# A change to a kernel

A Trainium2 kernel in raw Bass for eight cores. Each change is traced through the code before it is run; then its result is given, and at the end why.

## The inputs

From the reference program:

~~~python
D_MODEL = 1024
BATCH = 8
SEQ = 2048
DEPTH = 1
DEC_BATCH = 128
DEC_SEQ = 4
PAST_LEN = 16384
PAGE_SIZE = 128
N_META = 16
POOL_WINDOWS = (2, 4, 8, 16)
N_POOL_GROUPS = len(POOL_WINDOWS)
POOL_W = D_MODEL // 2
POOL_GC = POOL_W // N_POOL_GROUPS
POOL_BUF = max(POOL_WINDOWS) - 1
CONV_W = D_MODEL - POOL_W
CONV_HEADS = 4
CONV_K = 3
CONV_BUF = CONV_K - 1
MIX_W = POOL_W + CONV_W
IN_W = POOL_W + 3 * CONV_W
D_FF = 4 * D_MODEL
EPS = 1e-6
kernel_name = "hymba_pool_shortconv_decode_step"
def setup_inputs(seed: int = 0) -> dict:
    key = jax.random.key(seed)
    ks = jax.random.split(key, 16)
    f32 = jnp.float32
    n = lambda k, s, sc: jax.random.normal(k, s, f32) * sc
    return {
        "x_prompt": n(ks[0], (BATCH, SEQ, D_MODEL), 1.0),
        "x_sample": n(ks[1], (DEC_BATCH, DEC_SEQ, D_MODEL), 1.0),
        "state_pool": n(ks[2], (DEPTH, DEC_BATCH, POOL_BUF, POOL_W), 1.0),
        "state_conv": n(ks[3], (DEPTH, DEC_BATCH, CONV_BUF, CONV_W), 1.0),
        "meta_tokens": n(ks[4], (N_META, D_MODEL), 1.0),
        "norm1_g": 1.0 + n(ks[5], (DEPTH, D_MODEL), 0.05),
        "w_in": n(ks[6], (DEPTH, D_MODEL, IN_W), D_MODEL ** -0.5),
        "pool_w": n(ks[7], (DEPTH, N_POOL_GROUPS, POOL_GC, POOL_GC), POOL_GC ** -0.5),
        "pool_scale": 1.0 + n(ks[8], (DEPTH, POOL_W), 0.1),
        "conv_w": n(ks[9], (DEPTH, CONV_K, CONV_W), CONV_K ** -0.5),
        "w_out": n(ks[10], (DEPTH, MIX_W, D_MODEL), MIX_W ** -0.5),
        "norm2_g": 1.0 + n(ks[11], (DEPTH, D_MODEL), 0.05),
        "w1": n(ks[12], (DEPTH, D_MODEL, D_FF), D_MODEL ** -0.5),
        "w2": n(ks[13], (DEPTH, D_FF, D_MODEL), D_FF ** -0.5),
        "final_g": 1.0 + n(ks[14], (D_MODEL,), 0.05),
    }
~~~

## The kernel

This version passes the check below. Parts that the changes do not touch are left out, as marked.

~~~python
import contextlib
import numpy as np
import concourse.bass as bass
import concourse.mybir as mybir
from concourse.bass_utils import run_bass_kernel_spmd
F32 = mybir.dt.float32
BF16 = mybir.dt.bfloat16
U8 = mybir.dt.uint8
ALU = mybir.AluOpType
AF = mybir.ActivationFunctionType
N_CORES = 8
D = 1024
# ... lines 13 to 16 left out
NS = NSEQ_S * TS
# ... lines 18 to 20 left out
NG = len(PROMPT_COLS)
LAST = NG - 1
SKIP = tuple(NMETA if g == 0 else 0 for g in range(NG))
CSKIP = tuple(NMETA - 2 if g == 0 else 0 for g in range(NG))
SCOLS = tuple(NS if g == LAST else 0 for g in range(NG))
M_OUT = tuple(PROMPT_COLS[g] + SCOLS[g] for g in range(NG))
N_IN = tuple(SKIP[g] + M_OUT[g] for g in range(NG))
NB = max(N_IN)
H = 16
UL = H + max(PROMPT_COLS)
NBLK = 4
NSTEP = NBLK * NG
TM = M_OUT[LAST] // 2
UP7 = tuple(range(2, 19))
DOWN7 = tuple(range(1, 18))
DOWN8 = (0, 18)
DIFF3 = (2, 3, 4, 5, 6, 9, 14)
class Engine:
    def __init__(self, queue):
        self.queue = queue
        self.passed = {}
    def wait_ge(self, sem, count):
        if count > self.passed.get(id(sem), 0):
# ... lines 44 to 50 stand in the diff
        return nc.dram_tensor(name, list(shape), F32, kind="ExternalOutput").ap()
    xg = [din("x%d" % g, [4, 128, 1024] if g < 2 else [128, 8, N_IN[g]]) for g in range(NG)]
    cst_d = din("cst", [128, 40])
    sp_d = din("sp", [128, 4, 240])
    sc_d = din("sc", [128, 4, 32])
    win0_d = din("win0", [4, 128, 2, 4, 128])
    win_d = din("win", [3, 4, 128, 8, 128])
    pwt_d = din("pwt", [128, 4, 128])
    wout_d = din("wout", [2, 128, 4, 1024])
    w1_d = din("w1", [8, 128, 8, 512])
    w2_d = din("w2", [4, 4, 128, 8, 256])
    yg = [dout("y%d" % g, [4, 128, 2, M_OUT[g]] if g < LAST else [2, 2, 128, 4, TM]) for g in range(NG)]
    npp = dout("npp", [128, 4, 15])
# ... lines 64 to 70 stand in the diff
        if at is None:
            off = cur[0]
            cur[0] += (nbytes + 63) // 64 * 64
        else:
            off = at
        assert off + nbytes <= TOTAL, (off, nbytes)
        v = big[:, off:off + nbytes].bitcast(dt)
        if pattern:
            v = v.rearrange(pattern, **kw)
        return v
    X_OFF, X = [], []
# ... lines 82 to 100 left out
    WIN = [carve(8 * 512 * 2, BF16, "p (c k e) -> p c k e", c=4, k=8) for _ in range(4)]
    WOUT_OFF = cur[0]
    WOUT = carve(8 * 1024 * 2, BF16, "p (k e) -> p k e", k=8)
# ... lines 104 to 109 left out
    PT = [carve(UL * 4, F32) for _ in range(2)]
    R2_END = cur[0]
    MD_OFF = cur[0]
    MD = [carve(8 * NB * 2, BF16, "p (k n) -> p k n", k=8) for _ in range(2)]
    CV_OFF = cur[0]
    carve(4 * M_OUT[LAST] * 4, F32)
    CV0 = carve(2 * NB * 4, F32, "p (t n) -> p t n", t=2, at=CV_OFF)
    CV1 = carve(2 * NB * 4, F32, "p (t n) -> p t n", t=2, at=UBS_OFF)
    CVL = carve(4 * M_OUT[LAST] * 4, F32, "p (t n) -> p t n", t=4, at=CV_OFF)
    SQ_OFF = cur[0]
    SQ = [carve(2 * NB * 4, F32, "p (t n) -> p t n", t=2) for _ in range(2)]
    ACC = carve(2 * NB * 4, F32, "p (t n) -> p t n", t=2)
    HI_OFF = cur[0]
    HI = carve(NB * 2, BF16)
    LO = carve(NB * 2, BF16)
    RS = carve(NB * 4, F32)
    PWF = carve(512 * 4, F32, "p (g c) -> p g c", g=4, at=H2_OFF[4])
    PWS = carve(512 * 2, BF16, "p (g c) -> p g c", g=4, at=H2_OFF[4] + 2048)
    CT = carve(4 * NB * 4, F32, "p (c n) -> p c n", c=4, at=H2_OFF[2])
    STG = [carve(4096, F32, "p (k n) -> p k n", k=2, at=o) for o in [X_OFF[2] + 4096 * j for j in range(3)] + [X_OFF[3] + 8192]]
    U1 = carve(4 * UL * 4, F32, "p (c n) -> p c n", c=4, at=X_OFF[3])
# ... lines 131 to 137 stand in the diff
    assert A2_OFF[0] + 8 * NB * 2 <= R2_END and A2_OFF[0] >= R2 + 4 * UL * 4 + 4 * 304 * 4
    A2 = [carve(8 * NB * 2, BF16, "p (c n) -> p c n", c=8, at=o) for o in A2_OFF]
    MD1_OFF = MD_OFF + 8 * NB * 2
    WS1 = [{j: wtile(R2 + (3 * u + q) * 2048) for q, j in enumerate((1, 2, 4))} for u in range(2)]
    SPLIT = [carve(2 * 256 * 2, BF16, "p (k f) -> p k f", k=2, at=o) for o in (R2 + 16384, MD1_OFF + 6144)]
    WS2 = [{1: wtile(R2 + 12288), 2: wtile(R2 + 14336), 4: wtile(MD1_OFF)}, {1: wtile(MD1_OFF + 2048), 2: wtile(MD1_OFF + 4096)}]
    assert R2 + 16384 + 1024 <= A2_OFF[0] and MD1_OFF + 6144 + 1024 <= CV_OFF
    HALF = 4 * (NB // 2) * 2
    ASUM_OFF, XSUM_OFF, RT_OFF = CV_OFF, CV_OFF + 3 * HALF, CV_OFF + 6 * HALF
    RT = [carve(NB * 4, F32, at=RT_OFF + j * NB * 4) for j in range(4)]
    assert RT_OFF + 4 * NB * 4 <= cur[0]
    RB = [carve(2 * NB * 4, F32, "p (t n) -> p t n", t=2, at=MD1_OFF + i * 2 * NB * 4) for i in range(2)]
    S3L = [[wtile(R0 + (2 * layer + u) * 2048) for u in range(2)] for layer in range(2)]
    RBL = [carve(2 * NB * 4, F32, "p (t n) -> p t n", t=2, at=R0 + 8192 + i * 2 * NB * 4) for i in range(2)]
    SQL = [carve(2 * NB * 4, F32, "p (t n) -> p t n", t=2, at=H2_OFF[0] + i * 2 * NB * 4) for i in range(2)]
    ACCL = carve(2 * NB * 4, F32, "p (t n) -> p t n", t=2, at=H2_OFF[1])
    HIL, LOL = (carve(NB * 2, BF16, at=H2_OFF[1] + 2 * NB * 4 + i * NB * 2) for i in range(2))
    RSL = carve(NB * 4, F32, at=H2_OFF[1] + 2 * NB * 4 + 2 * NB * 2)
    assert 4 * NB * 4 <= 8 * N_IN[0] * 2 and 4 * NB * 4 <= 8 * N_IN[1] * 2
    HIN, LON = (carve(NB * 2, BF16, at=R0 + 8192 + i * NB * 2) for i in range(2))
    RSN = carve(NB * 4, F32, at=R0 + 8192 + 2 * NB * 2)
    def squares(v):
        n = M_OUT[v % 5]
        at = [H2_OFF[0], H2_OFF[0] + 2 * NB * 4, H2_OFF[1], H2_OFF[1] + 2 * NB * 4]
        if v == 11:
            at = [H2_OFF[2], at[2], H2_OFF[2] + 2 * NB * 4, at[3]]
        return [carve(2 * n * 4, F32, "p (t n) -> p t n", t=2, at=o) for o in at]
    TSQ = carve(2 * M_OUT[LAST] * 4, F32, "p (t n) -> p t n", t=2, at=RT_OFF)
    OUT = [carve(8 * TM * 4, F32, "p (k n) -> p k n", k=8, at=H2_OFF[2 + i]) for i in range(2)]
# ... lines 167 to 169 left out
    PSP = [psall[:, i * 1024:(i + 1) * 1024].rearrange("p (t n) -> p t n", t=2) for i in range(4)]
# ... lines 171 to 179 left out
    def ahalves(i):
        h = M_OUT[i % NG] // 2
        return [[A2[i % 2][:, 4 * k:4 * k + 4, c * h:(c + 1) * h] for c in range(2)] for k in range(2)]
    def sums_at(off, g):
        h = M_OUT[g] // 2
        return [carve(4 * h * 2, BF16, "p (k n) -> p k n", k=4, at=off + j * 4 * h * 2) for j in range(4 if g == LAST else 3)]
    def xsums(i):
        t = sums_at(XSUM_OFF, i % NG)
        return {1: t[0], 2: t[1], 4: t[2], 3: t[3] if i % NG == LAST else xhalves(i % NG)[0][1]}
    def asums(i):
        t = sums_at(ASUM_OFF, i % NG)
# ... lines 191 to 203 stand in the diff
    def stats(v):
        if v in (10, 11):
            return squares(v)[1:], squares(v)[0], HIN, LON, RSN
        return (SQ, ACC, HI, LO, RS) if v < 10 else (SQL, ACCL, HIL, LOL, RSL)
    def square_at(v, j):
        sq, acc, hi, lo, rs = stats(v)
        return acc if j == 0 else sq[j - 1] if v in (10, 11) else sq[j % 2]
    def four(kind, i):
        return [(kind, i, p) for p in range(4)]
    def two(kind, g):
        return [(kind, g, p) for p in range(2)]
# ... lines 215 to 218 left out
    for i in range(NSTEP - 3):
        ROUND += [("D", i, u) for u in range(2)] if i in DOWN7 else [("d", i, p) for p in DORDER[i]]
        ROUND += [("U", i + 2, u) for u in range(2)]
    ROUND += [("D", 17, u) for u in range(2)] + four("d", 18) + four("f", NSTEP - 1) + four("f", NSTEP)
# ... lines 223 to 225 left out
    for kind, g, p in ROUND:
# ... lines 227 to 242 left out
        elif kind == "f" and g in FPLACE:
# ... lines 244 to 249 left out
        reach[2 * q] = reach[2 * q + 1] = (TM if (kind, g) in (("f", NSTEP - 1), ("f", NSTEP)) else M_OUT[g % NG] if kind in "odf"
# ... lines 251 to 257 left out
    def downs(i):
        return 2 * sum(j < i for j in DOWN7)
# ... lines 260 to 278 left out
    def tail_pair(p):
        return PSP[(p + 1) % 2]
    def tail_squares(half, p):
        return (TSQ if p == 0 else SQL[p % 2])[:, :, half * TM:half * TM + TM]
    SQUARE_V = (0, 5, 76, 80)
    with contextlib.ExitStack() as st:
        def sem(name):
            return st.enter_context(nc.semaphore(name))
        cst_in, pwf_in, sp_in, sc_in = sem("cst_in"), sem("pwf_in"), sem("sp_in"), sem("sc_in")
        x_in = [[sem("x%d_%d_in" % (g, j)) for j in range(4)] if g < 2 else sem("x%d_in" % g) for g in range(NG)]
        win0_in = [sem("win0_%d_in" % j) for j in range(4)]
        win_in = [None] + [[sem("win%d_%d_in" % (q, c)) for c in range(4)] for q in range(1, 4)]
        wout_in = [sem("wout%d_in" % j) for j in range(2)]
        w1_in = [[sem("w1_%d_%d_in" % (i, h)) for h in range(2)] for i in range(2)]
        w2_in = [sem("w2_%d_in" % p) for p in range(4)]
        npp_out, nps_out, ncp_out, ncs_out, y_out = sem("npp_out"), sem("nps_out"), sem("ncp_out"), sem("ncs_out"), sem("y_out")
        ones_set, ones32_set, zero_set, psc_set = sem("ones_set"), sem("ones32_set"), sem("zero_set"), sem("psc_set")
        gained_v, gained_a, first_sq, first_sum = sem("gained_v"), sem("gained_a"), sem("first_sq"), sem("first_sum")
        cast_v, cast_a = sem("cast_v"), sem("cast_a")
        u_full, c_full, h_full, b_full, o_full = sem("u_full"), sem("c_full"), sem("h_full"), sem("b_full"), sem("o_full")
        f_full, d_full, t_full, stat_full, fold_full = sem("f_full"), sem("d_full"), sem("t_full"), sem("stat_full"), sem("fold_full")
        u_out_v, u_out_a, us_out, c_out_v, c_out_a, cs_out = sem("u_out_v"), sem("u_out_a"), sem("us_out"), sem("c_out_v"), sem("c_out_a"), sem("cs_out")
        u_taken = sem("u_taken")
        z_done, y_done, x_mixed, relu_done, x_added = sem("z_done"), sem("y_done"), sem("x_mixed"), sem("relu_done"), sem("x_added")
        squared_v, squared_a = sem("squared_v"), sem("squared_a")
        up_full, up_last_full, down_full, down_last_full = sem("up_full"), sem("up_last_full"), sem("down_full"), sem("down_last_full")
        down_added, down_last_added, taken, made = sem("down_added"), sem("down_last_added"), sem("taken"), sem("made")
        seeded = sem("seeded")
        rectified, raised = sem("rectified"), sem("raised")
        w1_sum, w1_diff, w2_sum, w2_diff = sem("w1_sum"), sem("w1_diff"), sem("w2_sum"), sem("w2_diff")
        x_sum, x_diff, a_sum = sem("x_sum"), sem("x_diff"), sem("a_sum")
        u_halo, scan0_done, scan_done, ws_kept, pool0_done, pool_done, spool = (sem("u_halo"), sem("scan0_done"), sem("scan_done"), sem("ws_kept"),
                                                                                 sem("pool0_done"), sem("pool_done"), sem("spool"))
        tap = [sem("tap%d" % c) for c in range(4)]
        stap = [sem("stap%d" % c) for c in range(4)]
        z_halo = [sem("z_halo%d" % c) for c in range(4)]
        pws_set, wout_folded = sem("pws_set"), sem("wout_folded")
        sq_done, sum_chain, hi_done, ln_done, rs_done, applied = sem("sq_done"), sem("sum_chain"), sem("hi_done"), sem("ln_done"), sem("rs_done"), sem("applied")
        t_added, t_sq, t_sum, t_gain_a, t_gain_p, t_ln, t_rs, t_scaled = (sem("t_added"), sem("t_sq"), sem("t_sum"), sem("t_gain_a"), sem("t_gain_p"),
                                                                          sem("t_ln"), sem("t_rs"), sem("t_scaled"))
# ... lines 319 to 322 left out
        def downed(n, j):
            return (down_last_full, n) if j == 4 else (down_full, 6 * (n - 1) + ORDER[j])
# ... lines 325 to 334 left out
        def w2_ready(b, u, j):
            return (w2_diff, 2 * b + u + 1) if j == 3 else (w2_sum, 3 * (2 * b + u) + (1, 2, 4).index(j) + 1)
        def x_ready(i, j):
            return (x_diff, sum(v <= i for v in DIFF3)) if j == 3 else (x_sum, 3 * (ups(i) // 2) + (2, 1, 4).index(j) + 1)
        def a_ready(i, j):
            return a_sum, 4 * (downs(i) // 2) + (3, 2, 1, 4).index(j) + 1
        def emptied(kind, g, p, first=0):
# ... lines 342 to 344 left out
            if kind == "D":
                return added(downs(g) + p + 1, {1: 4, 5: 3, 2: 2}[first])
# ... lines 347 to 359 left out
        def squared(i, p):
            at = relus(i) + p
            on_v = sum(relus(v // 4) + v % 4 <= at for v in SQUARE_V)
            return (squared_v, on_v) if 4 * i + p in SQUARE_V else (squared_a, at + 1 - on_v)
# ... lines 364 to 369 left out
        def _(queue):
# ... lines 371 to 422 left out
        def _(queue):
# ... lines 424 to 428 left out
            def warm(n):
                for _ in range(n):
                    queue.matmul(out=PSP[2][:, 1, 0:128], lhsT=ONES, rhs=ONES, start=True, stop=True)
            def gained(g, k):
                if g == 0:
                    e.wait_ge(gained_v, k + 1)
                elif k in (1, 4, 6, 7):
# ... lines 436 to 438 left out
            def first_stat(j):
                e.wait_ge(first_sum, j + 1)
                ins = queue.matmul(out=PSP[3][:, 0, 0:N_IN[0]], lhsT=ONES32, rhs=SQ4[j][:, 0, 0:N_IN[0]], start=(j == 0), stop=(j == 3))
                if j == 3:
                    ins.then_inc(stat_full, 1)
# ... lines 444 to 446 left out
            def u_step(g, j):
# ... lines 448 to 450 left out
                for c in range(4):
                    ps = claim("u", g, c // 2) if j == 0 and c % 2 == 0 else PSP[pair("u", g, c // 2)]
                    for k in (2 * j, 2 * j + 1):
                        gained(g, k)
                        ins = queue.matmul(out=ps[:, c % 2, 0:N_IN[g]], lhsT=WIN0K[:, k, c, :], rhs=H2[g][:, k, :], start=(k == 0), stop=(k == 7))
                    if j == 3 and c % 2 == 1:
                        ins.then_inc(u_full, 1)
# ... lines 458 to 467 left out
            def fold(q):
# ... lines 469 to 474 left out
                for t in range(2):
                    ins = queue.matmul(out=PSP[3][:, t, :], lhsT=PWS[:, q, :], rhs=WOUT[:, q, t * 512:(t + 1) * 512], start=True, stop=True)
                ins.then_inc(fold_full, 1)
            def in_proj(kind, g, p, full, fold_at=None, stat_at=None, sum_at=None):
# ... lines 479 to 481 left out
                ps = claim(kind, g, p)
                for t in range(2):
# ... lines 484 to 486 left out
                    for k in range(8):
# ... lines 488 to 493 left out
                        ins = queue.matmul(out=ps[:, t, 0:n], lhsT=WIN0K[:, k, c, :] if q == 0 else WIN[q][:, c, k, :], rhs=H2[g][:, k, skip:],
# ... lines 495 to 497 left out
                ins.then_inc(full, 1)
            def mixed_chunk(g, k):
# ... lines 500 to 503 left out
                elif k < 4:
# ... lines 505 to 514 left out
            def out_proj(g, p, stat_at=None):
                n, m = M_OUT[g], MD[g % 2]
                order = (4, 5, 6, 7, 0, 1, 2, 3) if g == 0 else (4, 5, 0, 1, 2, 3, 6, 7)
                ps = claim("o", g, p)
                parts = (order[:6], order[6:]) if p == 0 else (order,)
                for part in parts:
                    for t in range(2):
                        d = 2 * p + t
                        for k in part:
# ... lines 524 to 526 left out
                            ins = queue.matmul(out=ps[:, t, 0:n], lhsT=WOUT[:, k, d * 128:(d + 1) * 128], rhs=m[:, k, 0:n],
                                               start=(k == order[0]), stop=(k == order[7]))
                ins.then_inc(o_full, 1)
            def up(i, p, stat_at=None):
                b, g = divmod(i, NG)
                n, h = M_OUT[g], p // 2
                ps = claim("f", i, p)
                e.wait_ge(w1_in[b % 2][h], 16 * (b // 2 + 1))
                for t in range(2):
                    f = 2 * (p % 2) + t
                    for k in range(8):
# ... lines 538 to 541 left out
                        ins = queue.matmul(out=ps[:, t, 0:n], lhsT=W1H[b % 2][h][:, k, f * 128:(f + 1) * 128], rhs=H2[g][:, k, SKIP[g]:],
                                           start=(k == 0), stop=(k == 7))
                ins.then_inc(f_full, 1)
# ... lines 545 to 548 left out
            def product(kind, i, u, j, first, w, x, done):
                h, out = M_OUT[i % NG] // 2, bank(kind, i, u, first)
                if j == 4:
                    widen((kind, i, u, 1), x)
                for t in range(2):
                    for k in range(4):
                        ins = queue.matmul(out=out[:, t * h:(t + 1) * h], lhsT=rows(w, k)[:, t * 128:(t + 1) * 128], rhs=x[:, k, 0:h],
                                           start=(j == first != 2 and t + k == 0), stop=(t == 1 and k == 3), skip_group_check=True)
                ins.then_inc(done, 1)
            def up_head(i, u):
                b, x, n = i // NG, xhalves(i % NG), ups(i) + u
                w, xs = w1q(b, u), xsums(i)
# ... lines 561 to 564 left out
                product("U", i, u, 1, 1, [w[0][0]], x[0][0], up_full)
# ... lines 566 to 569 left out
                product("U", i, u, 5, 5, w1s(b, u, 1), xs[1], up_full)
            def up_body(i, u, between=None):
                b, x, n = i // NG, xhalves(i % NG), ups(i) + u
                w, xs = w1q(b, u), xsums(i)
# ... lines 574 to 576 left out
                product("U", i, u, 6, 1, w1s(b, u, 2), xs[2], up_full)
                product("U", i, u, 2, 2, [w[0][1]], x[1][0], up_full)
                if between is not None:
                    between()
                e.wait_ge(*w1_ready(b, u, 4))
                e.wait_ge(*took(n + 1, 5))
                product("U", i, u, 3, 5, w1s(b, u, 4), x[1][1], up_full)
                e.wait_ge(*w1_ready(b, u, 3))
                e.wait_ge(*x_ready(i, 3))
                e.wait_ge(*took(n + 1, 6))
                product("U", i, u, 7, 1, w1s(b, u, 3), xs[3], up_full)
            def up_last(i, u):
                b, n = i // NG, ups(i) + u
                e.wait_ge(*x_ready(i, 4))
                e.wait_ge(*built(n + 1, 22))
# ... lines 592 to 598 stand in the diff
                for before in BEFORE["D", i, u, 1]:
                    e.wait_ge(*emptied(*before))
                product("D", i, u, 1, 1, [w[0][0]], x[0][0], down_full)
                e.wait_ge(w2_in[2 + u], 16 * (b + 1))
                for before in BEFORE["D", i, u, 5]:
                    e.wait_ge(*emptied(*before))
                e.wait_ge(*w2_ready(b, u, 1))
                e.wait_ge(*a_ready(i, 1))
# ... lines 607 to 613 stand in the diff
                product("D", i, u, 6, 1, w2s(b, u, 2), xs[2], down_full)
                product("D", i, u, 2, 2, [w[0][1]], x[1][0], down_full)
                e.wait_ge(*w2_ready(b, u, 4))
                e.wait_ge(*added(n + 1, 5))
                product("D", i, u, 3, 5, w2s(b, u, 4), x[1][1], down_full)
                e.wait_ge(*w2_ready(b, u, 3))
                e.wait_ge(*a_ready(i, 3))
# ... lines 621 to 630 stand in the diff
                ps = claim("d", i, p)
                e.wait_ge(w2_in[p], 16 * (b + 1))
                for t in range(2):
                    for f in range(8):
# ... lines 635 to 641 stand in the diff
                ins.then_inc(d_full, 1)
            def tail_up(half, p):
                lo, h = half * TM, p // 2
                ps = claim("f", NSTEP - 1 + half, p)
                for t in range(2):
                    f = 2 * (p % 2) + t
                    for k in range(8):
                        ins = queue.matmul(out=ps[:, t, 0:TM], lhsT=W1H[1][h][:, k, f * 128:(f + 1) * 128], rhs=H2[LAST][:, k, lo:lo + TM],
                                           start=(k == 0), stop=(k == 7))
                ins.then_inc(f_full, 1)
            def tail_down(half, p, part=None):
                i = 4 * half + p
                if i < 2:
                    e.wait_ge(relu_done, relus(NSTEP) + (2, 4)[i])
                else:
                    e.wait_ge(t_added, i - 1)
                for t in range(2):
                    for f in range(8):
# ... lines 660 to 666 stand in the diff
                out = PSP[2][:, half, 0:TM]
                e.wait_ge(t_sum, (3, 4)[half])
                parts = (0, 2, 3) if half else (0,)
                for p in parts:
                    if p:
                        e.wait_ge(t_sq, 4 * half + p + 1)
                    for t in range(2):
                        ins = queue.matmul(out=out, lhsT=ONES32, rhs=tail_squares(half, p)[:, t, :], start=(p + t == 0), stop=(p == parts[-1] and t == 1))
                ins.then_inc(stat_full, 1)
            e.wait_ge(ones_set, 1)
            warm(90)
# ... lines 678 to 817 left out
        def pool0(e, queue, g):
            u, L = ubuf(g), H + PROMPT_COLS[g]
            u_there(e, g, 0)
            if g >= 2:
                e.wait_ge(o_full, 4 * (g - 2) + 4)
# ... lines 823 to 843 left out
        def free_a2(e, i, p):
# ... lines 845 to 852 left out
            elif i == 1:
                e.wait_ge(o_full, 20)
            else:
                before = min(i, NSTEP - 1) - 2
                if before in DOWN7:
                    e.wait_ge(down_last_full, downs(before + 1))
                else:
                    e.wait_ge(d_full, plain(before + 1))
        def rbuf(i, p):
            return (RB if i < 2 else RBL)[p % 2]
        def region_free(e):
            e.wait_ge(spool, 16)
            e.wait_ge(pool_done, 15)
            e.wait_ge(y_done, 10)
            for done in (npp_out, nps_out, ncp_out, ncs_out):
                e.wait_ge(done, 16)
        def weight_sum(queue, dst, w, s1, s2, j):
            (a11, a12), (a21, a22) = w
            p, q, op = {1: (a21, a22, ALU.add), 2: (s1, a11, ALU.subtract), 4: (a12, s2, ALU.subtract), 3: (a11, a21, ALU.subtract)}[j]
            return queue.tensor_tensor(out=dst, in0=p, in1=q, op=op)
        def sum_w2(e, queue, b, u, j):
            e.wait_ge(w2_in[u], 16 * (b + 1))
            e.wait_ge(w2_in[2 + u], 16 * (b + 1))
            if j == 3:
                e.wait_ge(*w2_ready(b, u, 1))
                if b == 0:
                    e.wait_ge(d_full, DORDER[0].index(2 + u) + 1)
                elif b == NBLK - 1:
                    e.wait_ge(up_last_full, ups(NG * b))
            else:
                if b:
                    e.wait_ge(down_last_full, downs(NG * b - 1) + u + 1)
                else:
                    region_free(e)
                    for v in range(4):
                        e.wait_ge(*squared(1, v))
                if j > 1:
# ... lines 890 to 898 stand in the diff
        @block.vector
        def _(queue):
            e = Engine(queue)
            def gain(g, k):
                e.wait_ge(cst_in, 16)
                e.wait_ge(x_in[g][k // 2], 16)
                queue.tensor_scalar(out=H2[g][:, k:k + 1, :], in0=X[g][:, k:k + 1, :], scalar1=g1T[:, k:k + 1], scalar2=None, op0=ALU.mult).then_inc(gained_v, 1)
            def halves(g, j, sq, after=0):
                n = N_IN[g]
                t = SQ4[j]
                e.wait_ge(first_sq, sq)
# ... lines 910 to 947 left out
            def z_out(g, p):
                c0, lo, n = 2 * p, (0 if g == 0 else H) + CSKIP[g], PROMPT_COLS[g] + SKIP[g] - CSKIP[g]
                ps = PSP[pair("h", g, p)]
# ... lines 951 to 957 left out
                ins = queue.tensor_tensor(out=z, in0=ps[:, :, 0:n], in1=y, op=ALU.mult)
                if SCOLS[g]:
                    zs = ZBS[:, c0:c0 + 2, 32:96]
                    e.wait_ge(cs_out, p + 1)
                    ins = queue.tensor_tensor(out=zs, in0=ps[:, :, n:n + NS], in1=zs, op=ALU.mult)
                ins.then_inc(z_done, 1)
# ... lines 964 to 989 left out
            def pool(g, c):
                w, L, i = POOL_WIN[c], H + PROMPT_COLS[g], 3 * g + c - 1
                e.wait_ge(scan_done, i + 1)
                if g >= 2:
                    e.wait_ge(o_full, 4 * (g - 2) + 4)
                queue.scalar_tensor_tensor(out=MD[g % 2][:, c, 0:L - H], in0=ubuf(g)[:, c, H:L], scalar=-float(w), in1=PT[i % 2][:, H:L],
                                           op0=ALU.mult, op1=ALU.add).then_inc(pool_done, 1)
            def spool0():
                e.wait_ge(us_out, 1)
                e.wait_ge(sp_in, 16)
                e.wait_ge(o_full, 12)
# ... lines 1001 to 1016 left out
            def y_out_pair(g, p):
# ... lines 1018 to 1023 left out
                if g >= 2:
                    e.wait_ge(o_full, 4 * (g - 2) + 4)
                queue.tensor_tensor(out=MD[g % 2][:, 4 + c0:6 + c0, 0:n], in0=PSP[pair("b", g, p)][:, :, 0:n], in1=cvbuf(g, p)[:, :, 0:n], op=ALU.mult).then_inc(y_done, 1)
            def add_mixed(g, p):
                x = xcols(g, 2 * p, 2 * p + 2)
                e.wait_ge(o_full, 4 * g + p + 1)
# ... lines 1030 to 1035 left out
            def apply(v, k):
# ... lines 1037 to 1040 left out
                elif v == 4:
                    e.wait_ge(fold_full, 4)
                elif 5 <= v < 10:
# ... lines 1044 to 1048 left out
            def sum_w1(b, u, j):
# ... lines 1050 to 1053 left out
                if j == 3:
# ... lines 1055 to 1057 left out
                    elif b == NBLK - 1:
# ... lines 1059 to 1064 left out
                weight_sum(queue, w1s(b, u, j)[0], w1q(b, u), WS1[u][1], WS1[u][2], j).then_inc(w1_diff if j == 3 else w1_sum, 1)
# ... lines 1066 to 1069 left out
            def sum_x(i, j):
# ... lines 1071 to 1076 left out
                elif g < 2:
# ... lines 1078 to 1080 left out
                elif j != 3:
                    e.wait_ge(*x_ready(i, 2))
                column_sum(xhalves(g), xsums(i), j).then_inc(x_diff if j == 3 else x_sum, 1)
            def sum_a(i, j):
                for p in range(4):
                    hidden(e, i, p)
                n = downs(i) // 2
                if j == 3:
                    e.wait_ge(y_done, 10)
                else:
                    e.wait_ge(stat_full, 10)
                    if n:
                        e.wait_ge(down_last_full, 2 * n)
                    e.wait_ge(*a_ready(i, 3 if j == 2 else 2))
                column_sum(ahalves(i), asums(i), j).then_inc(a_sum, 1)
# ... lines 1096 to 1104 left out
            def add_down(i, u, j):
                g, h, n = i % NG, M_OUT[i % NG] // 2, downs(i) + u
# ... lines 1107 to 1111 left out
                queue.tensor_tensor(out=x, in0=bank("D", i, u, first).rearrange("p (t n) -> p t n", t=2), in1=x, op=ALU.add).then_inc(down_last_added if j == 4 else down_added, 1)
            def square(i, p, m, lo, n):
# ... lines 1114 to 1116 left out
                queue.tensor_tensor(out=A2[m][:, 2 * p:2 * p + 2, lo:lo + n], in0=r, in1=r, op=ALU.mult).then_inc(squared_v, 1)
            def tail_add(half, p):
                i = 4 * half + p
                x = X[LAST][:, 2 * p:2 * p + 2, half * TM:half * TM + TM]
                e.wait_ge(t_full, i + 1)
                queue.tensor_tensor(out=x, in0=tail_pair(p)[:, :, 0:TM], in1=x, op=ALU.add).then_inc(t_added, 1)
            def tail_scale(half, j):
# ... lines 1124 to 1128 left out
                queue.tensor_tensor(out=y, in0=y, in1=PSP[2][:, half, 0:TM].unsqueeze(1).to_broadcast([128, 4, TM]), op=ALU.mult).then_inc(t_scaled, 1)
            queue.memset(ONES, 1.0 / D).then_inc(ones_set, 1)
            queue.memset(ONES32, 1.0 / D).then_inc(ones32_set, 1)
# ... lines 1132 to 1368 left out
            def down_first(i):
# ... lines 1370 to 1393 left out
                add_down(i, 0, 4)
                add_down(i, 1, 6)
                if i == 17:
                    apply(10, 5)
                    apply(10, 6)
                elif i < 16:
                    sum_x(i + 2, 1)
                add_down(i, 1, 2)
                add_down(i, 1, 3)
                if i % NG == 3:
                    sum_w1(b + 1, 0, 3)
# ... lines 1405 to 1427 stand in the diff
            for i in range(NSTEP - 3):
                b, last = i // NG, i % NG == LAST
                if i == 0:
                    sum_w1(0, 0, 3)
                    sum_w1(0, 1, 3)
                    add_mlp(0, 0)
                    for k in range(3):
                        apply(9, k)
                    sum_x(2, 3)
                    sum_x(2, 2)
                    add_mlp(0, 2)
# ... lines 1439 to 1444 left out
                    sum_w2(e, queue, 0, 0, 1)
                    sum_x(2, 4)
                    add_mlp(0, 3)
                    sum_w2(e, queue, 0, 0, 2)
                    sum_w2(e, queue, 0, 0, 4)
                    sum_w2(e, queue, 0, 0, 3)
# ... lines 1451 to 1474 left out
                    sum_x(i + 3, 3)
                if i % NG == 3:
                    sum_w1(b + 1, 1, 2)
                    sum_w1(b + 1, 1, 4)
                    sum_w1(b + 1, 1, 3)
                if i == 0:
                    for j in (1, 2, 4, 3):
                        sum_w2(e, queue, 0, 1, j)
                if i + 1 in DOWN7:
                    sum_a(i + 1, 1)
                    sum_a(i + 1, 4)
# ... lines 1486 to 1492 stand in the diff
                    sum_w1(b + 1, 0, 2)
            down_first(17)
            fold_sum(e, queue, 11)
            apply(10, 7)
            add_down(17, 1, 4)
            low_part(e, queue, 11)
            add_mlp(18, 0)
            apply(11, 0)
            apply(11, 1)
            add_mlp(18, 1)
            for k in range(2, 5):
# ... lines 1504 to 1511 left out
            square(19, 0, 1, 0, TM)
# ... lines 1513 to 1515 left out
            square(20, 0, 1, TM, TM)
# ... lines 1517 to 1541 left out
        def _(queue):
# ... lines 1543 to 1568 left out
            def sq(v, j):
# ... lines 1570 to 1572 left out
                elif v < 10:
                    e.wait_ge(x_mixed, 4 * g + j + 1)
                elif 15 + g in DOWN8:
# ... lines 1576 to 1578 left out
                else:
                    e.wait_ge(*added(downs(15 + g) + j % 2 + 1, 3 if j < 2 else 4))
                if v == 2 and j < 3:
                    e.wait_ge(stat_full, 2)
                elif v == 11:
# ... lines 1584 to 1586 left out
                elif v == 12 and j < 3:
                    e.wait_ge(sum_chain, chain(11) + 3)
                elif j == 3 and v != 10:
                    e.wait_ge(sum_chain, chain(v) + 1)
                elif v != 10:
# ... lines 1592 to 1633 left out
            def u_out(g, p):
                c0, n = 2 * p, PROMPT_COLS[g]
                ps = PSP[pair("u", g, p)]
# ... lines 1637 to 1642 left out
                queue.copy(out=UB[:, c0:c0 + 2, H:H + n], in_=ps[:, :, 0:n]).then_inc(u_out_a, 1)
                if SCOLS[g]:
                    e.wait_ge(y_done, 8)
                    queue.copy(out=UBS[:, c0:c0 + 2, 240:304], in_=ps[:, :, n:n + NS]).then_inc(us_out, 1)
            def c_out(g, p):
                c0, n = 2 * p, PROMPT_COLS[g]
                ps = PSP[pair("c", g, p)]
# ... lines 1650 to 1652 left out
                queue.copy(out=ZB[:, c0:c0 + 2, H:H + n], in_=ps[:, :, 0:n]).then_inc(c_out_a, 1)
                if SCOLS[g]:
                    queue.copy(out=ZBS[:, c0:c0 + 2, 32:96], in_=ps[:, :, n:n + NS]).then_inc(cs_out, 1)
# ... lines 1656 to 1666 left out
            def relu(i, p, n):
                e.wait_ge(f_full, firsts(i) + p + 1)
                if i == 0:
                    e.wait_ge(o_full, 16)
# ... lines 1671 to 1675 left out
            def square(i, p, m, lo, n):
                e.wait_ge(relu_done, relus(i) + p + 1)
                free_a2(e, i, p)
                queue.activation(out=A2[m][:, 2 * p:2 * p + 2, lo:lo + n], in_=rbuf(i, p)[:, :, 0:n], func=AF.Square).then_inc(squared_a, 1)
# ... lines 1680 to 1700 left out
            def seed(i, u):
                e.wait_ge(*downed(downs(i) + u + 1, 1))
                for before in BEFORE["D", i, u, 2]:
                    e.wait_ge(*emptied(*before))
                queue.copy(out=bank("D", i, u, 2), in_=bank("D", i, u, 1)).then_inc(seeded, 1)
            def lifted_from(i, u, q):
                return bank("U", i, u, 1 if q == 21 else 2) if q in (21, 11) else kept(u, {12: 6, 22: 5}[q])[:, 0:M_OUT[i % NG]]
            def rectify(i, u, q):
# ... lines 1709 to 1711 left out
                elif q == 11:
# ... lines 1713 to 1716 left out
            def raise_(i, u, q):
# ... lines 1718 to 1722 left out
                out = A2[i % 2][:, 4 * f + 2 * u:4 * f + 2 * u + 2, c * h:(c + 1) * h]
# ... lines 1724 to 1757 left out
            def tail_square(half, p):
# ... lines 1759 to 1766 left out
                queue.activation(out=tail_squares(half, p), in_=X[LAST][:, 2 * p:2 * p + 2, half * TM:half * TM + TM], func=AF.Square).then_inc(t_sq, 1)
            def tail_gain(half, k):
                e.wait_ge(t_added, 4 * half + k // 2 + 1)
                queue.activation(out=OUT[half][:, k:k + 1, :], in_=X[LAST][:, k:k + 1, half * TM:half * TM + TM], func=AF.Copy, scale=fgT[:, k:k + 1]).then_inc(t_gain_a, 1)
            def tail_log(half):
                e.wait_ge(stat_full, 15 + half)
                e.wait_ge(*(t_rs, 1) if half else (rs_done, 16))
                queue.activation(out=RS[:, 0:TM], in_=PSP[2][:, half, 0:TM], func=AF.Ln, bias=EPS).then_inc(t_ln, 1)
            def tail_rms(half):
                e.wait_ge(t_ln, half + 1)
                queue.activation(out=PSP[2][:, half, 0:TM], in_=RS[:, 0:TM], func=AF.Exp, scale=-0.5).then_inc(t_rs, 1)
# ... lines 1778 to 1963 left out
            relu(19, 0, TM)
# ... lines 1965 to 1967 left out
            relu(19, 1, TM)
            sq(13, 3)
            square(19, 1, 1, 0, TM)
            for p in (2, 3):
                relu(19, p, TM)
                square(19, p, 1, 0, TM)
            relu(20, 0, TM)
            relu(20, 1, TM)
            square(20, 1, 1, TM, TM)
            relu(20, 2, TM)
            square(20, 2, 1, TM, TM)
            high(13)
            relu(20, 3, TM)
            square(20, 3, 1, TM, TM)
# ... lines 1982 to 2005 left out
        def _(queue):
            e = Engine(queue)
            e.wait_ge(x_in[1][0], 16)
            for q in range(1, 4):
                for c in range(4):
                    queue.dma_start(out=WIN[q][:, c:c + 1], in_=win_d[q - 1, c:c + 1].rearrange("c p k e -> p c k e")).then_inc(win_in[q][c], 16)
            for j in range(2):
                queue.dma_start(out=WOUT[:, 4 * j:4 * j + 4, :], in_=wout_d[j]).then_inc(wout_in[j], 16)
            def load_w1(b, h):
                if b == 0:
                    e.wait_ge(*((u_full, 10), (c_full, 10))[h])
                elif b == 1:
                    e.wait_ge(*((h_full, 10), (b_full, 10))[h])
# ... lines 2019 to 2031 stand in the diff
                total = tail_squares(half, 0)
                queue.tensor_tensor(out=total, in0=total, in1=tail_squares(half, p), op=ALU.add).then_inc(t_sum, 1)
            def tail_gain(k):
                e.wait_ge(t_added, 4 + k // 2 + 1)
                queue.tensor_scalar(out=OUT[1][:, k:k + 1, :], in0=X[LAST][:, k:k + 1, TM:2 * TM], scalar1=fgT[:, k:k + 1], scalar2=None, op0=ALU.mult).then_inc(t_gain_p, 1)
            pool0(e, queue, 0)
            pool0(e, queue, 1)
            conv_rms(e, queue, 0, 0)
            conv_rms(e, queue, 0, 2)
            conv_rms(e, queue, 0, 3)
# ... lines 2042 to 2049 left out
            low_part(e, queue, 4)
            load_w1(0, 0)
            load_w1(0, 1)
            add_squares(e, queue, 7, 3)
            fold_sum(e, queue, 7)
            low_part(e, queue, 7)
            add_squares(e, queue, 8, 1)
            spool_add(e, queue, 3, 0)
            add_squares(e, queue, 8, 2)
            spool_add(e, queue, 3, 1)
            add_squares(e, queue, 8, 3)
# ... lines 2061 to 2074 stand in the diff
            e.wait_ge(*built(ups(18) + 2, 22))
            for v in (11, 12, 13):
                for j in range(1, 4):
                    add_squares(e, queue, v, j)
            fold_sum(e, queue, 13)
            for p in range(1, 4):
                tail_sum(0, p)
            tail_sum(1, 1)
            for k in range(4, 8):
                tail_gain(k)
    return nc
def kernel(x_prompt, x_sample, state_pool, state_conv, meta_tokens, norm1_g, w_in, pool_w, pool_scale, conv_w,
# ... lines 2087 to 2104 left out
    for c in range(N_CORES):
        m = dict(shared)
        sl = slice(c * NSEQ_S, (c + 1) * NSEQ_S)
        xs = x_sample[sl].transpose(1, 0, 2).reshape(NS, D)
        cols = np.concatenate([meta, x_prompt[c], xs], axis=0)
        at = 0
        for g in range(NG):
            x = feat(cols[at:at + N_IN[g]])
            m["x%d" % g] = f(np.pad(x.reshape(128, 4, 2 * N_IN[g]).transpose(1, 0, 2), ((0, 0), (0, 0), (0, 1024 - 2 * N_IN[g])))) if g < 2 else x
            at += N_IN[g]
# ... lines 2115 to 2122 left out
    y_prompt = np.empty((N_CORES, SEQ, D), np.float32)
    y_sample = np.empty((N_CORES * NSEQ_S, TS, D), np.float32)
# ... lines 2125 to 2128 left out
    for c in range(N_CORES):
# ... lines 2130 to 2133 left out
        y_sample[sl] = y[SEQ:].reshape(TS, NSEQ_S, D).transpose(1, 0, 2)
# ... lines 2135 to 2139 left out
~~~

## The check

Each version is built for the chip and then run in the instruction-level simulator with its race detector on. The run must end, and the outputs must be finite and agree with the reference within bounds. A version can fail by a data race, a semaphore race, a deadlock, NaN or inf, wrong values, a read of memory that it has not written, or a refusal by the build. The simulator fills memory that was never written with NaN and refuses most reads of bytes that still belong to an earlier tile.

## Change 1, to the kernel above

~~~diff
--- before.py
+++ after.py
@@ -44,7 +44,7 @@
             self.queue.wait_ge(sem, count)
             self.passed[id(sem)] = count
 def build_nc():
-    nc = bass.Bass("TRN2", target_bir_lowering=False)
+    nc = bass.Bass("TRN2", target_bir_lowering=False, dynamic_dma_scratch_size=8192)
     def din(name, shape):
         return nc.dram_tensor(name, list(shape), F32, kind="ExternalInput").ap()
     def dout(name, shape):
@@ -64,7 +64,7 @@
     ncp = dout("ncp", [128, 4, 2])
     nps = dout("nps", [128, 4, 240])
     ncs = dout("ncs", [128, 4, 32])
-    TOTAL = 212736
+    TOTAL = 220928
     big = nc.alloc_sbuf_tensor("big", [128, TOTAL], U8)
     cur = [0]
     def carve(nbytes, dt, pattern=None, at=None, **kw):
@@ -131,7 +131,9 @@
     assert 4 * NB * 4 <= 8 * N_IN[2] * 2 and 4 * UL * 4 <= 8192 <= 8 * N_IN[3] * 4 - 4096
     RSD = [[carve(NB * 4, F32, at=X_OFF[4] + (2 * g + j) * NB * 4) for j in range(2)] for g in range(2)]
     W1H = [[carve(8 * 512 * 2, BF16, "p (k f) -> p k f", k=8, at=R0 + (2 * i + h) * 8192) for h in range(2)] for i in range(2)]
-    W2B = carve(8 * 1024 * 2, BF16, "p (o c d) -> p o c d", o=4, c=8, at=WOUT_OFF)
+    W2S = [carve(8 * 256 * 2, BF16, "p (c d) -> p c d", c=8, at=WOUT_OFF + p * 4096) for p in range(4)]
+    W2S += [carve(8 * 256 * 2, BF16, "p (c d) -> p c d", c=8) for _ in range(2)]
+    W2_AT = ((0, 1, 2, 3), (4, 0, 5, 2), (1, 4, 3, 5), (0, 1, 2, 3))
     def wtile(off):
         return carve(4 * 256 * 2, BF16, "p (k f) -> p k f", k=4, at=off)
     A2_OFF = (R2 + 18176, MD_OFF)
@@ -191,13 +193,15 @@
         return {1: t[0], 2: t[1], 4: t[2], 3: ahalves(i)[0][1]}
     def w1q(b, u):
         return [[W1H[b % 2][h][:, 4 * k:4 * k + 4, 256 * u:256 * u + 256] for k in range(2)] for h in range(2)]
-    def w2q(u):
-        return [[W2B[:, 2 * h + u, 4 * k:4 * k + 4, :] for k in range(2)] for h in range(2)]
+    def w2p(b, p):
+        return W2S[W2_AT[b][p]]
+    def w2q(b, u):
+        return [[w2p(b, 2 * h + u)[:, 4 * k:4 * k + 4, :] for k in range(2)] for h in range(2)]
     def w1s(b, u, j):
         return [WS1[u][j] if j != 3 else w1q(b, u)[1][0] if b < NBLK - 1 else S3L[0][u]]
     def w2s(b, u, j):
         if j == 3:
-            return [w2q(u)[1][0] if b < NBLK - 1 else S3L[1][u]]
+            return [w2q(b, u)[1][0] if b < NBLK - 1 else S3L[1][u]]
         return SPLIT if (u, j) == (1, 4) else [WS2[u][j]]
     def rows(pieces, k):
         return pieces[0][:, k, :] if len(pieces) == 1 else pieces[k // 2][:, k % 2, :]
@@ -592,7 +596,7 @@
                 product("U", i, u, 4, 1, [w1q(b, u)[1][1]], xsums(i)[4], up_last_full)
             def down_head(i, u):
                 b, x = i // NG, ahalves(i)
-                w, xs = w2q(u), asums(i)
+                w, xs = w2q(b, u), asums(i)
                 e.wait_ge(w2_in[u], 16 * (b + 1))
                 for p in range(4):
                     hidden(e, i, p)
@@ -607,7 +611,7 @@
                 product("D", i, u, 5, 5, w2s(b, u, 1), xs[1], down_full)
             def down_body(i, u):
                 b, x, n = i // NG, ahalves(i), downs(i) + u
-                w, xs = w2q(u), asums(i)
+                w, xs = w2q(b, u), asums(i)
                 e.wait_ge(*w2_ready(b, u, 2))
                 e.wait_ge(*a_ready(i, 2))
                 e.wait_ge(seeded, n + 1)
@@ -621,10 +625,10 @@
                 e.wait_ge(*added(n + 1, 6))
                 product("D", i, u, 7, 1, w2s(b, u, 3), xs[3], down_full)
             def down_last(i, u):
-                n = downs(i) + u
+                b, n = i // NG, downs(i) + u
                 e.wait_ge(*a_ready(i, 4))
                 e.wait_ge(*added(n + 1, 7))
-                product("D", i, u, 4, 1, [w2q(u)[1][1]], asums(i)[4], down_last_full)
+                product("D", i, u, 4, 1, [w2q(b, u)[1][1]], asums(i)[4], down_last_full)
             def down(i, p, last=None):
                 b, g = divmod(i, NG)
                 n = M_OUT[g]
@@ -635,7 +639,7 @@
                         hidden(e, i, f // 2)
                         if (t, f) == (1, 7):
                             widen(("d", i, p), A2[i % 2])
-                        ins = queue.matmul(out=ps[:, t, 0:n], lhsT=W2B[:, p, f, t * 128:(t + 1) * 128], rhs=A2[i % 2][:, f, 0:n],
+                        ins = queue.matmul(out=ps[:, t, 0:n], lhsT=w2p(b, p)[:, f, t * 128:(t + 1) * 128], rhs=A2[i % 2][:, f, 0:n],
                                            start=(f == 0), stop=(f == 7))
                     if t == 0 and last is not None:
                         last()
@@ -660,7 +664,7 @@
                         hidden(e, NSTEP - 1 + half, f // 2)
                         if part is not None and (t, f) == part:
                             tail_stat(0)
-                        ins = queue.matmul(out=tail_pair(p)[:, t, 0:TM], lhsT=W2B[:, p, f, t * 128:(t + 1) * 128], rhs=A2[1][:, f, half * TM:half * TM + TM],
+                        ins = queue.matmul(out=tail_pair(p)[:, t, 0:TM], lhsT=w2p(NBLK - 1, p)[:, f, t * 128:(t + 1) * 128], rhs=A2[1][:, f, half * TM:half * TM + TM],
                                            start=(f == 0), stop=(f == 7))
                 ins.then_inc(t_full, 1)
             def tail_stat(half):
@@ -890,9 +894,9 @@
                     e.wait_ge(*w2_ready(b, u, j // 2))
             pieces = w2s(b, u, j)
             if len(pieces) == 1:
-                weight_sum(queue, pieces[0], w2q(u), WS2[u][1], WS2[u][2], j).then_inc(w2_diff if j == 3 else w2_sum, 1)
+                weight_sum(queue, pieces[0], w2q(b, u), WS2[u][1], WS2[u][2], j).then_inc(w2_diff if j == 3 else w2_sum, 1)
             else:
-                (a11, a12), (a21, a22) = w2q(u)
+                (a11, a12), (a21, a22) = w2q(b, u)
                 for k in range(2):
                     ins = queue.tensor_tensor(out=pieces[k], in0=a12[:, 2 * k:2 * k + 2, :], in1=WS2[u][2][:, 2 * k:2 * k + 2, :], op=ALU.subtract)
                 ins.then_inc(w2_sum, 1)
@@ -1405,23 +1409,20 @@
                 add_down(i, 1, 7)
             def border_down(i):
                 b = i // NG
-                sum_w2(e, queue, b, 0, 2)
-                sum_w2(e, queue, b, 0, 4)
+                sum_w2(e, queue, b, 1, 1)
                 add_down(i, 0, 5)
-                sum_w2(e, queue, b, 0, 3)
                 add_down(i, 0, 6)
                 sum_x(i + 2, 2)
                 add_down(i, 0, 2)
+                sum_w2(e, queue, b, 1, 2)
                 add_down(i, 0, 3)
-                sum_w2(e, queue, b, 1, 1)
                 add_down(i, 0, 7)
-                sum_w2(e, queue, b, 1, 2)
+                sum_w2(e, queue, b, 1, 4)
                 add_down(i, 1, 5)
-                sum_w2(e, queue, b, 1, 4)
+                sum_w2(e, queue, b, 1, 3)
                 add_down(i, 0, 4)
                 add_down(i, 1, 6)
                 sum_x(i + 2, 1)
-                sum_w2(e, queue, b, 1, 3)
                 add_down(i, 1, 2)
                 add_down(i, 1, 3)
                 add_down(i, 1, 7)
@@ -1486,7 +1487,8 @@
                 if i % NG == 2 and b < NBLK - 1:
                     sum_w1(b + 1, 0, 1)
                 if i + 1 in (5, 10, 15):
-                    sum_w2(e, queue, b + 1, 0, 1)
+                    for j in (1, 2, 4, 3):
+                        sum_w2(e, queue, b + 1, 0, j)
                 make(i + 2, 1, 12)
                 make(i + 2, 1, 22)
                 if i % NG == 2 and b < NBLK - 1:
@@ -2019,13 +2021,15 @@
                 else:
                     e.wait_ge(up_last_full, ups(NG * (b - 1)))
                 queue.dma_start(out=W1H[b % 2][h], in_=w1_d[2 * b + h]).then_inc(w1_in[b % 2][h], 16)
-            def load_w2(b):
-                for p in (0, 2, 1, 3):
-                    if b == 0:
-                        e.wait_ge(o_full, 20)
-                    else:
-                        e.wait_ge(down_last_full, downs(NG * b - 1) + p % 2 + 1)
-                    queue.dma_start(out=W2B[:, p], in_=w2_d[b, p]).then_inc(w2_in[p], 16)
+            def load_w2(b, u):
+                if b == 0:
+                    e.wait_ge(o_full, 20)
+                elif b == 1 and u == 0:
+                    e.wait_ge(w2_in[3], 16)
+                else:
+                    e.wait_ge(down_last_full, downs(NG * (b - 1 + u) - 1) + 2 - u)
+                for p in (u, 2 + u):
+                    queue.dma_start(out=w2p(b, p), in_=w2_d[b, p]).then_inc(w2_in[p], 16)
             def tail_sum(half, p):
                 e.wait_ge(t_sq, 4 * half + p + 1)
                 e.wait_ge(t_sum, 3 * half + p - 1)
@@ -2061,14 +2065,18 @@
             load_w1(1, 0)
             load_w1(1, 1)
             add_squares(e, queue, 9, 1)
-            load_w2(0)
+            load_w2(0, 0)
+            load_w2(0, 1)
+            load_w2(1, 0)
             load_w1(2, 0)
             load_w1(2, 1)
-            load_w2(1)
+            load_w2(1, 1)
+            load_w2(2, 0)
             load_w1(3, 0)
             load_w1(3, 1)
-            load_w2(2)
-            load_w2(3)
+            load_w2(2, 1)
+            load_w2(3, 0)
+            load_w2(3, 1)
             e.wait_ge(*x_ready(18, 1))
             for j in range(1, 4):
                 add_squares(e, queue, 10, j)
~~~

### Trace

1. The hunks, in order.
 - `dynamic_dma_scratch_size=8192` is set and TOTAL goes from 212736 to 220928.
 - W2B (16384 bytes) becomes W2S: four 4096-byte slots at WOUT_OFF plus two newly carved ones, with W2_AT mapping (b, p) to a slot.
 - `w2p`, `w2q(b, u)` and `w2s` take the block.
 - down_head, down_body, down_last, down, tail_down and sum_w2 use the new names.
 - border_down drops its four u=0 sums; the loop now makes all four at the end of i = 4, 9, 14.
 - load_w2 is split by u, with new waits on o_full, w2_in[3] and down_last_full.
 - The load sequence on the last queue is reordered.

2. Space. 224 KiB is 229376 bytes. Less 16384 that is about 208 KiB, and the old TOTAL sat a little below. Less 8192 it is about 216 KiB, and 220928 sits as far below. The two carves take 2 × 4096 = 8192, a multiple of 64, and every old cursor value was at most 212736, so the new end is at most 220928. Slots 0 to 3 land where `W2B[:, p]` did. The RT assertion compares against a cursor now 8192 higher, but RT_OFF has not moved and it held before. Space closes.

3. Smaller descriptor scratch. The Trainium skill's SBUF page says the carveout holds the SWDGE descriptor rings. Each load_w2 DMA moves contiguous rows of 8 KiB into 128 partitions, so the descriptor lists are short. No printed line shows an overflow.

4. Slot map. u=0 uses p 0 and 2, u=1 uses p 1 and 3. Block 0: u0 in slots 0,2; u1 in 1,3. Block 1: u0 in 4,5; u1 in 0,2. Block 2: u0 in 1,3; u1 in 4,5. Block 3: u0 in 0,2; u1 in 1,3. No block uses a slot twice.

5. Are slots overwritten while still read? NG is 5 (NSTEP 20, NBLK 4). The wait is `downs(NG * (b - 1 + u) - 1) + 2 - u`.
 - (1,1): downs(4)+1 = 7, the last product of D(4,0), which ends use of slots 0,2 by block 0.
 - (2,0): downs(4)+2 = 8, D(4,1), freeing 1,3.
 - (2,1): downs(9)+1 = 17, D(9,0), freeing 4,5.
 - (3,0): downs(9)+2 = 18, D(9,1), freeing 0,2.
 - (3,1): downs(14)+1 = 27, D(14,0), freeing 1,3.
 
 The Vector sums read each slot before down_body's `w2_ready` waits for 2, 4 and 3, which precede down_last, so those reads are covered. Slot data closes.

6. Do the hoisted sums upset counts or scratch tiles? w2_sum needs u0 1,2,4, then u1 1,2,4; the new sequence gives that, and w2_diff gets u0 then u1. WS2[0] is rewritten after `down_last_full >= downs(NG*b-1)+1`, WS2[1] after +2. The j=3 sum for b=3 waits for up_last_full at ups(15) = 26, all before step 15's steps need it. Counts agree.

7. Could it deadlock? At i=4 the Vector queue waits for D(4,0) and for w2_in[0], w2_in[2] at 32, from load (1,0), issued long before. border_down(5) begins with sum_w2(1,1,1), waiting for D(4,1) and w2_in[1], w2_in[3] at 32; load (1,1) needs only D(4,0). For b=2, load (2,1) stands behind load_w1(3,·), which waits for U(9), issued after D(7), and then D(9,0). For b=3, load (3,1) stands behind D(9,1) and D(14,0). None needs a later border add. No cycle.

8. Semaphore counts of the loads. Every block adds 16 to w2_in[p], and consumers wait for 16·(b+1). Before the change, load b waited for down_last_full of the last step of block b-1, which had itself waited for w2_in at 16·b; so the earlier load had fully landed. Question: does each new wait still imply that?
 - w2_in[1] and w2_in[3]: (2,1) waits for D(9,0), after D(5,1) consumed load (1,1). Ordered. (3,1) likewise, and (1,1) follows block 0's step 0, which waited for 16.
 - w2_in[0] and w2_in[2], from block 0 to 1: the queue waits for `w2_in[3]` at 16. The DMA page says SWDGE posts +1 from all 16 engines, each a strongly ordered write landing after that engine's earlier writes; the p=3 load was issued last, so on that account the p=0 and p=2 counts have reached 16.

9. From block 1 to 2 on w2_in[0] and w2_in[2]. Load (1,0) is issued early and raises them from 16 to 32. Load (2,0) raises them from 32 to 48 and waits for `down_last_full` at 8, D(4,1), a product of block 0. D(4,1) waited for w2_in at 16 only. The first waits for 32 are in sum_w2(1,0,·) on the Vector queue at the end of i=4 and in down_head(5,0); both stand behind D(4,0), and D(4,1) needs neither, since down_first already contains `add_down(i, 1, 7)`. Between the two loads the issuing queue waits for up_last_full and for D(4,0), D(4,1); none carries load (1,0)'s completion.

10. Does queue order close it? The skill's DMA page warns that two in-flight DMAs sharing one semaphore let a wait for 16·(k+1) pass early, because the later DMA's fast engines fill the count. Per-engine order does not prevent this: one engine may post for (1,0) and (2,0) while another still owes (1,0). So `w2_in[0] >= 32` can be met by increments from (2,0), and the sums sum_w2(1,0,·) could read slots 4,5 early. Nothing printed closes this.

11. Same pattern from block 2 to 3: load (3,0) waits for D(9,1), of block 1, while load (2,0) is consumed by w2_in at 48 only in block 2. It recurs on both semaphores.

12. Operands remain bf16 SBUF slices of the old shapes, and matmul and tensor_tensor uses are legal. Weighing: slot lifetimes, space and progress hold. The standing fault is w2_in[0] and w2_in[2], where successive loads are ordered by no wait covering the earlier completion. In practice the early load lands long before, so values would likely be right; an ordering check, however, should report that different increments can meet the wait. If same-queue DMA completions count as ordered, the version passes; otherwise the forecast is a semaphore race.

Verdict before the run: it fails with a semaphore race (chance of passing: 36 in 100).

### Result

The version failed with a semaphore race.

~~~text
SemaphoreRace: DVE (I-7188) waits for semaphore $137 w2_0_in >= 32, which can be met by Pool (I-9528) (incremented it to 32) and also by Pool (I-9537) (incremented it to 48): on hardware the wait may pass after either.
~~~

## Trying a fix

Steps 9 to 11 found it: on `w2_0_in` the wait of I-7188 for 32 can be met by I-9528 to 32 or I-9537 to 48, loads (1,0) and (2,0). `load_w2` must wait for the previous block's count on each `w2_in[p]`; load (3,0) and `w2_in[2]` need it too.

~~~diff
--- before.py
+++ after.py
@@ -2030,4 +2030,5 @@
                     e.wait_ge(down_last_full, downs(NG * (b - 1 + u) - 1) + 2 - u)
                 for p in (u, 2 + u):
+                    e.wait_ge(w2_in[p], 16 * b)
                     queue.dma_start(out=w2p(b, p), in_=w2_d[b, p]).then_inc(w2_in[p], 16)
             def tail_sum(half, p):
~~~

Each load now issues only after the previous load on its semaphore has reached its full 16, so its increments follow those that any earlier wait counted. For b = 0 the count is 0 and `Engine.wait_ge` emits nothing. The awaited load always stands earlier on the same queue and needs nothing later, so no cycle arises. Space and slots are unchanged. The remaining risk is a race among the hoisted sums or in left-out lines that this message hid. Chance of passing: 86 in 100.

The patched version passed the check.

The run confirms that the added wait closes the reported race; the patched version was not run on a chip. It cures the fault. What it gives up is that load (2,0) can no longer be issued while load (1,0) is in flight, nor load (3,0) while load (2,0) is. For loads (1,1), (2,1) and (3,1) the order already stood. With the new wait, `e.wait_ge(w2_in[3], 16)` looks redundant, since slots 4 and 5 are fresh; no run tested removing it, or load (3,0) alone.

## Why change 1 failed

For a wait for at least a count, a further increment is safe when it is ordered after the wait, or after the increments that the wait counted. The DMA page gives the reason: the later DMA's fast engines can fill the count of the earlier one.

Before the change, the old `load_w2(b)` waited for the last step of block b-1, whose products had already waited for that block's full count. The patch supplies the second kind of order, on the issuing queue.

By the DMA page a chip could read slot 4 early, before load (1,0) has written all of it. No run shows how often.

The trace in hindsight. Steps 9 and 10 decided it, and they hold.

Three slips. Step 1 lists the wait on `o_full` as new; `e.wait_ge(o_full, 20)` already stood in the old `load_w2`, as did a wait on `down_last_full` with another count, so only the wait on `w2_in[3]` is new in kind. Step 1 again: "drops its four u=0 sums"; the diff removes three from border_down (j = 2, 4, 3), since j = 1 already stood in the loop. Step 11: "only in block 2"; the first wait for 48 is `sum_w2` at i = 9, an iteration of block 1, though D(9,1) still does not need it.

Step 6's ups(15) = 26 rests on a left-out definition.

Step 12's doubt, whether same-queue completions count as ordered, is settled by the message for these two loads: being issued on one queue does not order their increments. The pass does not settle step 8's use of the wait on `w2_in[3]` between blocks 0 and 1, because in the patched version load (1,0) also waits for 16 on `w2_in[0]` and `w2_in[2]` themselves. The same added line covers step 11's second instance, which no run reported by itself.

To carry over. When a DMA load is issued earlier than before, check for each count on its semaphore that the wait gating the next load on it follows the previous full count, through a consumer's wait for it or a wait on the issuing queue, and not only the release of the buffer slot.
